# A change to a kernel

A Trainium2 kernel in raw Bass. Each change is traced through the code before it is run; then its result is given, and at the end why.

## The inputs

From the reference program:

~~~python
D_MODEL = 1024
BATCH = 1
SEQ = 256
DEPTH = 2
N_MIXERS = 3
D_FF = 2816
RMS_EPS = 1e-6
S5_WIDTH = D_MODEL
S5_GROUP = 16
S5_GROUPS = S5_WIDTH // S5_GROUP
S5_STATE = 64
S5_CHUNK = 128
S5_DT_MIN = 1e-3
S5_DT_MAX = 1e-1
SB_HEAD_DIM = 64
SB_HEADS = D_MODEL // SB_HEAD_DIM
SB_BLOCK = 128
LRU_WIDTH = D_MODEL
LRU_BLOCK_WIDTH = 256
LRU_BLOCKS = LRU_WIDTH // LRU_BLOCK_WIDTH
LRU_CONV = 4
LRU_C = 8.0
N_S5 = len(range(0, DEPTH, N_MIXERS))
N_SB = len(range(1, DEPTH, N_MIXERS))
N_LRU = len(range(2, DEPTH, N_MIXERS))
kernel_name = "hybrid_s5_stickbreak_rglru_macaron"
~~~

The reference program's inputs, by name, type and shape:

~~~text
x: float32 [1, 256, 1024]
ffn1_norm: float32 [2, 1024]
ffn1_w_in: float32 [2, 1024, 5632]
ffn1_w_out: float32 [2, 2816, 1024]
mix_norm: float32 [2, 1024]
ffn2_norm: float32 [2, 1024]
ffn2_w_in: float32 [2, 1024, 5632]
ffn2_w_out: float32 [2, 2816, 1024]
final_norm: float32 [1024]
s5_w_in: float32 [1, 1024, 1024]
s5_lam_re: float32 [1, 64, 64]
s5_lam_im: float32 [1, 64, 64]
s5_log_dt: float32 [1, 64]
s5_b_re: float32 [1, 64, 64, 16]
s5_b_im: float32 [1, 64, 64, 16]
s5_c_re: float32 [1, 64, 16, 64]
s5_c_im: float32 [1, 64, 16, 64]
s5_d: float32 [1, 1024]
s5_w_out: float32 [1, 1024, 2048]
sb_w_qkv: float32 [1, 1024, 3072]
sb_w_out: float32 [1, 1024, 1024]
lru_w_in: float32 [0, 1024, 2048]
lru_conv_w: float32 [0, 4, 1024]
lru_conv_b: float32 [0, 1024]
lru_w_a: float32 [0, 4, 256, 256]
lru_b_a: float32 [0, 4, 256]
lru_w_x: float32 [0, 4, 256, 256]
lru_b_x: float32 [0, 4, 256]
lru_lambda: float32 [0, 1024]
lru_w_out: float32 [0, 1024, 1024]
~~~

## The kernel

This version passes the check below. Parts that the changes do not touch are left out, as marked.

~~~python
import math
from contextlib import ExitStack
import concourse.bass as bass
from concourse import mybir
F32, F32R, BF16, I32 = mybir.dt.float32, mybir.dt.float32r, mybir.dt.bfloat16, mybir.dt.int32
ALU = mybir.AluOpType
ACT = mybir.ActivationFunctionType
P = 128
SEQ = 256
D = 1024
DF = 2816
KB = D // P
NF = DF // P
EPS = 1e-6
RAW = 3
RING = 4
FFN_UNITS = 3 * NF
S5_IN, S5_OUT = KB, 2 * KB
FFN_BASE = [0, FFN_UNITS + S5_IN + S5_OUT]
S5_BASE = FFN_UNITS
FFN_BASE += [FFN_BASE[1] + FFN_UNITS]
ATT_BASE = FFN_BASE[2] + FFN_UNITS
FFN_BASE += [ATT_BASE + 4 * KB]
UNITS = FFN_BASE[3] + FFN_UNITS
BODY = 4
PREP_TURNS = range(2, NF)
TURNS = (NF - 2) // BODY
WIDE_TURNS = BODY * TURNS - 1
assert (NF - 2) % BODY == 0 and (3 * BODY) % RAW == 0 and (3 * BODY) % RING == 0
STEP_ARRAYS, S5_ARRAYS = 4, 5
GROUP, STATE = 16, 64
PAIRS = 32
CH = 2 * GROUP
STEPS = 4
CHUNKS = SEQ // STEPS
QUARTERS = 4
# ... lines 37 to 43 stand in the diff
assert 2 ** len(ROTATIONS) == CHUNKS
HEAD = 64
NEG = -1e30
# ... lines 47 to 52 left out
def trunk(nc, x_in, gains, wstream, lam_re, lam_im, log_dt, b_re, b_im, c_re, c_im, skip, out):
    with ExitStack() as ctx:
        def sb(name, shape, dt=F32):
            return ctx.enter_context(nc.sbuf_tensor(name, shape, dt))
        def sem(name):
            return ctx.enter_context(nc.semaphore(name))
# ... lines 59 to 63 left out
        g_hi, g_lo = g_both[:, 0], g_both[:, 1]
        h_hi = sb("h_hi", [P, 2, SEQ], F32R)
        h_lo = sb("h_lo", [P, 2, SEQ], F32R)
        tmp = sb("tmp", [P, 2, 4, SEQ])
# ... lines 68 to 74 left out
        par = sb("par", [P, 20, PAIRS])
        par_i = sb("par_i", [P, PAIRS], I32)
        skip_col = sb("skip_col", [P, BLOCKS])
        with nc.sbuf_tensor("low_part", [P, 4096], F32) as low:
# ... lines 79 to 81 left out
        with nc.sbuf_tensor("s5_memory", [P, 26 * 1024], F32) as arena:
            pass
        state_in = [low[:, :].rearrange("p (a s) -> p a s", a=PAIRS),
                    arena[:, 0:4096].rearrange("p (a s) -> p a s", a=PAIRS)]
        toep = arena[:, 4096:8192].rearrange("p (a s) -> p a s", a=PAIRS)
        state_out = arena[:, 8192:16384].rearrange("p (r a s) -> p r a s", r=2, a=PAIRS)
        b_pow = arena[:, 16384:24576].rearrange("p (r a s) -> p r a s", r=2, a=PAIRS)
        c_zero = arena[:, 24576:26624].rearrange("p (r a s) -> p r a s", r=2, a=PAIRS)
        b_raw = arena[:, 0:1024].rearrange("p (r a h) -> p r a h", r=2, a=PAIRS)
        c_raw = arena[:, 1024:2048].rearrange("p (r a h) -> p r a h", r=2, a=PAIRS)
        dense = [arena[:, 4096 + 2048 * k:6144 + 2048 * k].rearrange("p (a j h) -> p a j h", a=PAIRS, j=STEPS)
                 for k in range(2)]
        powers = arena[:, 2048:2560].rearrange("p (w j r a) -> p w j r a", w=2, j=STEPS, r=2)
        pool_par = arena[:, 2560:2816].rearrange("p (k w r a) -> p k w r a", k=2, w=2, r=2)
        skip_diag = ssq[:, 0:BLOCKS * CH].rearrange("p (k c) -> p k c", k=BLOCKS)
        rot = arena[:, 16384:20480].rearrange("p (r a c) -> p r a c", r=2, a=PAIRS)
        rho = arena[:, 20480:22528].rearrange("p (a c) -> p a c", a=PAIRS)
        u = arena[:, 22528:24576].rearrange("p (a c) -> p a c", a=PAIRS)
        rot_tmp = arena[:, 24576:26624].rearrange("p (r a c) -> p r a c", r=2, a=PAIRS)
        state_im = arena[:, 24576:25600].rearrange("p (k a c) -> p k a c", k=2, a=QP)
        own_u = arena[:, 25600:26624].rearrange("p (k t n) -> p k t n", k=2, t=2)
        mod = tmp[:, :, :, :].rearrange("p a b t -> p (a b t)").rearrange("p (k n) -> p k n", k=4)
        v = sb("v", [P, 2, D])
# ... lines 105 to 108 left out
        sp_hi = sb("sp_hi", [P, 2, 384], F32R)
        sp_lo = sb("sp_lo", [P, 2, 384], F32R)
# ... lines 111 to 114 left out
        big = sb("big", [P, P])
        r_col = sb("r_col", [P, 2])
        ident_b = sb("ident_b", [P, P], BF16)
        big_b = sb("big_b", [P, P], BF16)
        squares_out = sb("squares_out", [P, KB, SEQ])
        g_out = sb("g_out", [P, KB, SEQ])
        acc = ctx.enter_context(nc.psum_tensor("acc", [P, 4, 512], F32))
        gu = ctx.enter_context(nc.psum_tensor("gu", [P, 2, 512], F32))
        mx = ctx.enter_context(nc.psum_tensor("mx", [P, 2, 512], F32))
        raw_in = [sem(f"raw_in{s}") for s in range(RAW)]
        hi_ready, lo_ready, unit_done = sem("hi_ready"), sem("lo_ready"), sem("unit_done")
        x_loaded = [sem(f"x_loaded{h}") for h in range(KB // 2)]
        first_half = [sem(f"first_half{unit}") for unit in range(2)]
        half_hi, half_lo, ones_ready = sem("half_hi"), sem("half_lo"), sem("ones_ready")
        gain_loaded, s5_loaded, steps_loaded = sem("gain_loaded"), sem("s5_loaded"), sem("steps_loaded")
        x_ready, ghi_ready, g_ready = sem("x_ready"), sem("ghi_ready"), sem("g_ready")
        sq_ready, sq_added = sem("sq_ready"), sem("sq_added")
        sum_ready, rstd_ready = sem("sum_ready"), sem("rstd_ready")
        root_ready = sem("root_ready")
        acc_ready = sem("acc_ready")
        gu_scaled, silu_ready, h_ready = sem("gu_scaled"), sem("silu_ready"), sem("h_ready")
        low_copied, gu_summed = sem("low_copied"), sem("gu_summed")
        hhi_ready, hlo_ready = sem("hhi_ready"), sem("hlo_ready")
        const_ready, eps_ready = sem("const_ready"), sem("eps_ready")
        par_ready, par_act, par_dve = sem("par_ready"), sem("par_act"), sem("par_dve")
# ... lines 140 to 146 stand in the diff
        u_ready, inflow_done, inflow_read = sem("u_ready"), sem("inflow_done"), sem("inflow_read")
        v_scanned, state_ready = sem("v_scanned"), sem("state_ready")
        y_done, z_ready, z_turned = sem("y_done"), sem("z_ready"), sem("z_turned")
        m_hi_ready, m_ready = sem("m_hi_ready"), sem("m_ready")
        sg_ready, mix_read = sem("sg_ready"), sem("mix_read")
        rcol_done, rcol_ready, v_ready = sem("rcol_done"), sem("rcol_ready"), sem("v_ready")
        att_const, qk_ready, logits_done = sem("att_const"), sem("qk_ready"), sem("logits_done")
        az_ready, ez_ready, ln_ready = sem("az_ready"), sem("ez_ready"), sem("ln_ready")
        sp_ready, arg_done = sem("sp_ready"), sem("arg_done")
        wts_ready, o_done = sem("wts_ready"), sem("o_done")
        dve_step, pool_step = sem("dve_step"), sem("pool_step")
        xg_ready, y_ready, stored = sem("xg_ready"), sem("y_ready"), sem("stored")
# ... lines 159 to 161 left out
        def turned_z(q):
            return acc[:, q, :].rearrange("p (j t c) -> p t c j", j=STEPS, t=2)
        def two_squares(p):
            return tmp[:, p % 2, 0:2, :].rearrange("p k t -> p (k t)")
# ... lines 166 to 170 left out
            return (state_in[k // 8][:, 4 * (k % 8):4 * (k % 8) + 4, :],
                    mx[:, k % 2, :].rearrange("p (a s) -> p a s", a=4))
        def out_bank(cb):
# ... lines 174 to 179 stand in the diff
        def slot(ring, unit):
            return unit % ring
        @block.sync
        def _(sp):
            def load(unit, s, turn):
                if turn is not None:
                    sp.wait_ge(lo_ready, turn)
# ... lines 187 to 190 left out
            for h in range(2):
                half = slice(D // 2 * h, D // 2 * (h + 1))
# ... lines 193 to 212 left out
            for h in range(KB // 2):
                sp.wait_ge(y_ready, h + 1)
                sp.dma_start(out[:, 2 * h:2 * h + 2, :], g_out[:, 2 * h:2 * h + 2, :]).then_inc(stored, 16)
            sp.wait_ge(stored, 16 * (KB // 2))
        @block.scalar
        def _(act):
            def split_hi(unit, s_raw, s_ring, known=None):
                act.wait_ge(raw_in[s_raw], 16 * (known if known is not None else unit // RAW + 1))
                if not isinstance(unit, int) or unit >= RING:
                    act.wait_ge(unit_done, unit - RING + 1)
                act.activation(w_hi[:, s_ring, :], raw[:, s_raw, :], ACT.Copy).then_inc(hi_ready, 1)
            def split_after(done):
                if done + RING < UNITS:
                    n = done + RING
                    split_hi(n, n % RAW, n % RING)
            def silu(n, f):
                act.wait_ge(gu_scaled, NF * n + f + 1)
# ... lines 230 to 236 stand in the diff
                    act.wait_ge(eps_ready, 1)
                else:
                    act.wait_ge(rstd_ready, n)
                act.activation(rstd[:, :], mx[:, 1, 0:SEQ], ACT.Sqrt, scale=1.0 / D,
                               bias=eps[:, :]).then_inc(root_ready, 1)
            def root_by_steps(n):
                act.wait_ge(sum_ready, n + 1)
                for j in range(STEPS):
                    rows = slice(CH * j, CH * (j + 1))
# ... lines 246 to 249 left out
            def ffn_first(n, norm_index):
                root(norm_index)
                split_after(FFN_BASE[n])
                silu(n, 0)
                round_h(n, 0)
                split_after(FFN_BASE[n] + 1)
            def ffn_second(n):
                g = gate_unit(FFN_BASE[n], 1)
                split_after(g)
                silu(n, 1)
# ... lines 260 to 291 stand in the diff
                ffn_turn(n, last)
            def scaled_block(n, d):
                if n == 0:
                    act.wait_ge(x_loaded[d // 2], 16)
                    act.wait_ge(gain_loaded, 16)
                else:
                    act.wait_ge(x_ready, KB * (n - 1) + d + 1)
                act.activation(g_hi[:, d, :], x[:, d, :], ACT.Copy,
                               scale=gain[:, n, d:d + 1]).then_inc(ghi_ready, 1)
            def squared_pair(n, p):
                two = x[:, 2 * p:2 * p + 2, :].rearrange("p k t -> p (k t)")
                if p == 0:
                    if n:
                        act.wait_ge(sum_ready, n)
                    dst = ssq[:, :]
                else:
                    if p == 3:
                        act.wait_ge(sq_added, 3 * n + 1)
                    dst = two_squares(p)
                act.activation(dst, two, ACT.Square).then_inc(sq_ready, 1)
# ... lines 312 to 315 left out
            def norm(n):
                for d in range(KB):
                    norm_block(n, d)
# ... lines 319 to 322 left out
            def s5_angles():
                pr = lambda k: par[:, k, :]
# ... lines 325 to 327 left out
            def read_turned(k):
                act.wait_ge(turned, k + 1)
                act.activation(*turned_state(k), ACT.Copy).then_inc(turned_read, 1)
            def read_kernels(half):
                act.wait_ge(zeroed, 1)
                act.wait_ge(kernels_done, half + 1)
                for a in range(2):
                    for j in range(STEPS):
                        last = act.activation(*toep_block(half, a, j), ACT.Copy)
                last.then_inc(toep_act, 1)
# ... lines 338 to 348 stand in the diff
                split_after(g0 + 1)
                round_h(0, f)
                if 0 <= early < 8:
                    read_turned(early + 1)
                if 8 <= late < 16:
                    read_turned(late + 1)
                split_after(g0 + 2)
            def s5_mixer():
                b = S5_BASE
                def inputs(q):
                    act.wait_ge(unit_done, b + 2 * q + 2)
                    if q == 0:
                        act.wait_ge(rot_ready, 1)
                    if q >= 2:
                        act.wait_ge(u_moved, q - 1)
                    act.activation(own_u[:, q % 2].rearrange("p t (j c) -> p t c j", j=STEPS),
                                   acc[:, q, :].rearrange("p (t c j) -> p t c j", t=2, j=STEPS),
                                   ACT.Copy).then_inc(u_copied, 1)
# ... lines 367 to 383 left out
                def round_z(q):
                    act.wait_ge(z_turned, q + 1)
                    act.activation(m_hi[:, 2 * q:2 * q + 2, :].rearrange("p t (c j) -> p t c j", j=STEPS),
                                   turned_z(q), ACT.Copy).then_inc(m_hi_ready, 2)
# ... lines 388 to 395 left out
                for cb in range(KB):
# ... lines 397 to 399 left out
                    act.wait_ge(unit_done, b + KB + 2 * cb + 2)
# ... lines 401 to 404 left out
            def attention():
# ... lines 406 to 442 left out
                for cb in range(KB):
# ... lines 444 to 453 left out
                    act.activation(m_hi[:, cb, :], acc[:, cb % 2, 0:SEQ], ACT.Copy).then_inc(m_hi_ready, 1)
# ... lines 455 to 464 left out
            for h in range(2):
                half = slice(D // 2 * h, D // 2 * (h + 1))
                for unit in range(2):
                    act.wait_ge(raw_in[unit] if h else first_half[unit], 16)
                    act.activation(w_hi[:, unit, half], raw[:, unit, half],
                                   ACT.Copy).then_inc(hi_ready if h else half_hi, 1)
                    pair = 2 * h + unit
                    scaled_block(0, 2 * pair)
                    scaled_block(0, 2 * pair + 1)
                    if pair:
                        squared_pair(0, pair - 1)
            split_hi(2, 2, 2)
            act.wait_ge(steps_loaded, 16 * STEP_ARRAYS)
            act.activation(par[:, 3, :], par[:, 2, :], ACT.Exp).then_inc(par_act, 1)
            squared_pair(0, 3)
# ... lines 480 to 482 left out
            s5_angles()
            ffn_second(0)
# ... lines 485 to 494 stand in the diff
                ffn_first(n, (2, 3, 5)[n - 1])
                ffn_second(n)
# ... lines 497 to 502 stand in the diff
            last_squares()
            root(6)
        @block.vector
        def _(dve):
            count = [0]
            def step(ins):
                count[0] += 1
                ins.then_inc(dve_step, 1)
                dve.wait_ge(dve_step, count[0])
            def split_lo(n):
                dve.wait_ge(hi_ready, n + 1)
                dve.tensor_tensor(w_lo[:, n % RING, :], raw[:, n % RAW, :], w_hi[:, n % RING, :].bitcast(F32),
                                  ALU.subtract).then_inc(lo_ready, 1)
            def split_after(done):
                if done + RING < UNITS:
                    split_lo(done + RING)
            def scale_gu(m, wait_units):
                dve.wait_ge(unit_done, wait_units)
                dve.tensor_tensor(tmp[:, m, 0:2, :], gu[:, m, :].rearrange("p (r t) -> p r t", r=2),
                                  rstd[:, :].unsqueeze(1).broadcast_to([P, 2, SEQ]), ALU.mult).then_inc(gu_scaled, 1)
            def hidden_high(m, n_f):
# ... lines 524 to 537 stand in the diff
                split_after(FFN_BASE[n])
                hidden(0, NF * n + 1)
                split_after(FFN_BASE[n] + 1)
            def ffn_second(n):
                g = gate_unit(FFN_BASE[n], 1)
                split_after(g)
                scale_gu(1, g + 2)
                hidden(1, NF * n + 2)
                split_after(g + 1)
            def sum_gu(m, n_wide, n_f):
                dve.wait_ge(low_copied, n_wide)
                dve.tensor_tensor(tmp[:, m, 0:2, :], (mx, gu)[m][:, :, 0:SEQ], tmp[:, m, 2:4, :],
                                  ALU.add).then_inc(gu_summed, 1)
                dve.wait_ge(gu_summed, n_wide)
                dve.tensor_tensor(tmp[:, m, 0:2, :], tmp[:, m, 0:2, :],
                                  rstd[:, :].unsqueeze(1).broadcast_to([P, 2, SEQ]), ALU.mult).then_inc(gu_scaled, 1)
            def ffn_turn(n, i):
                base = FFN_BASE[n]
                for m in range(BODY):
# ... lines 557 to 566 stand in the diff
                            dve.wait_ge(hi_ready, 3 * BODY * i + (n0 + 1))
                            dve.tensor_tensor(w_lo[:, n0 % RING, :], raw[:, n0 % RAW, :],
                                              w_hi[:, n0 % RING, :].bitcast(F32),
                                              ALU.subtract).then_inc(lo_ready, 1)
                        if k == 1 and not last_turn(m, i):
                            hidden(m % 2, f1)
            def ffn_loop(n, first, last):
                with dve.Fori(first, last) as i:
# ... lines 575 to 580 left out
            def low_part(n, d):
                dve.wait_ge(ghi_ready, KB * n + d + 1)
                dve.scalar_tensor_tensor(g_lo[:, d, :], x[:, d, :], gain[:, n, d:d + 1], g_hi[:, d, :].bitcast(F32),
                                         ALU.mult, ALU.subtract).then_inc(g_ready, 1)
            def ffn_update(n, bank):
                if bank < 3:
                    dve.wait_ge(acc_ready, 3 * n + bank + 1)
                else:
                    dve.wait_ge(unit_done, FFN_BASE[n] + FFN_UNITS)
                two = x[:, 2 * bank:2 * bank + 2, :].rearrange("p k t -> p (k t)")
                dve.scalar_tensor_tensor(two, acc[:, bank, :], 0.5, two, ALU.mult, ALU.add).then_inc(x_ready, 2)
            def norm(n, layer):
                for bank in range(5):
                    if bank < 4:
                        ffn_update(layer, bank)
                    if bank:
                        dve.wait_ge(x_ready, KB * (n - 1) + 2 * bank)
                        low_part(n, 2 * bank - 2)
                        low_part(n, 2 * bank - 1)
            def s5_product(k):
# ... lines 601 to 615 left out
                else:
                    dve.tensor_tensor(mine, mine, other, (ALU.subtract, ALU.add)[(r + w) % 2]).then_inc(dense_ready, 1)
            def s5_rotation(k, r):
# ... lines 619 to 621 left out
                l_re, l_im = (par[:, i, :].unsqueeze(2).broadcast_to([P, PAIRS, n]) for i in ROTATIONS[k])
# ... lines 623 to 628 left out
                step(dve.tensor_tensor(rot[:, r, :, n:2 * n], t[0], t[1], (ALU.subtract, ALU.add)[r]))
# ... lines 630 to 633 left out
                    for j in range(STEPS):
                        last = dve.tensor_copy(*toep_block(half, a, j))
                last.then_inc(toep_dve, 1)
# ... lines 637 to 642 stand in the diff
                scale_gu(f % 2, g0 + 2)
                if KERNEL_TURN < f <= KERNEL_TURN + 2:
                    read_kernels(f - KERNEL_TURN - 1)
                if 0 <= f - FIRST_ROTATED < 4:
                    if f == FIRST_ROTATED:
                        dve.wait_ge(rot_started, 1)
                    s5_rotation(SMALL_ROTATIONS + (f - FIRST_ROTATED) // 2, (f - FIRST_ROTATED) % 2)
                    if f == FIRST_ROTATED + 3:
# ... lines 651 to 657 stand in the diff
                    if p > 1:
                        dve.wait_ge(sq_added, 3 * n + p - 1)
                    dve.tensor_tensor(ssq[:, :], ssq[:, :], two_squares(p), ALU.add).then_inc(sq_added, 1)
# ... lines 661 to 664 left out
            def s5_scale_u(q):
                dve.wait_ge(u_moved, q + 1)
                dve.tensor_tensor(u[:, QP * q:QP * (q + 1), :], acc[:, q, :].rearrange("p (a c) -> p a c", a=QP),
                                  rstd_step[:, :].unsqueeze(1).broadcast_to([P, QP, CHUNKS]),
# ... lines 669 to 672 left out
            def s5_scan(q):
                dve.wait_ge(inflow_done, q + 1)
                if q:
                    dve.wait_ge(state_ready, q)
# ... lines 677 to 682 stand in the diff
                dve.tensor_tensor(mod[:, 0:2, :], flow[:, :, :], both, ALU.mult).then_inc(rotated, 1)
                dve.tensor_tensor(mod[:, 2, :], flow[:, 0, :], sin, ALU.mult)
                dve.tensor_tensor(mod[:, 3, :], flow[:, 1, :], cos, ALU.mult).then_inc(inflow_read, 1)
# ... lines 686 to 688 left out
                dve.tensor_tensor(mod[:, 3, :], mod[:, 3, :], mod[:, 2, :], ALU.subtract).then_inc(turned_back, 1)
# ... lines 690 to 693 left out
            def s5_state(q):
                both, cos, sin = tables(q)
                real = u[:, QP * q:QP * (q + 1), :]
                each = lambda k: mod[:, k, :].rearrange("p (a c) -> p a c", a=QP)[:, :, 0:CHUNKS - 1]
# ... lines 698 to 708 left out
                dve.tensor_tensor(state_im[:, q % 2, :, 1:CHUNKS], each(1), each(2), ALU.add).then_inc(state_ready, 1)
            def s5_low(q):
                dve.wait_ge(m_hi_ready, 2 * q + 2)
                m = (t[:, 2 * q:2 * q + 2, :].rearrange("p t (c j) -> p t c j", j=STEPS) for t in (m_lo, m_hi))
                lo, hi = m
# ... lines 714 to 716 left out
            def s5_mixer():
# ... lines 718 to 743 left out
                for cb in range(KB):
# ... lines 745 to 751 left out
                    dve.tensor_tensor(x[:, cb, :], x[:, cb, :], tmp[:, cb % 2, 3, :], ALU.add).then_inc(x_ready, 1)
# ... lines 753 to 756 left out
            def attention():
# ... lines 758 to 765 left out
                def scale_qk(cb):
                    dve.wait_ge(unit_done, b + KB + 2 * cb + 2)
# ... lines 768 to 771 left out
                def softplus(cb):
# ... lines 773 to 777 left out
                    dve.tensor_tensor(sp_lo[:, :, :], sp_[:, :, :], sp_hi[:, :, :].bitcast(F32),
                                      ALU.subtract).then_inc(sp_ready, 1)
                def low_o(cb):
                    dve.wait_ge(m_hi_ready, KB + cb + 1)
                    dve.tensor_tensor(m_lo[:, cb, :], acc[:, cb % 2, 0:SEQ], m_hi[:, cb, :].bitcast(F32),
                                      ALU.subtract).then_inc(m_ready, 1)
# ... lines 784 to 801 left out
                for cb in range(KB):
                    dve.wait_ge(unit_done, b + 3 * KB + cb + 1)
# ... lines 804 to 810 left out
            for h in range(2):
                half = slice(D // 2 * h, D // 2 * (h + 1))
                for unit in range(2):
                    dve.wait_ge(hi_ready if h else half_hi, unit + 1)
                    dve.tensor_tensor(w_lo[:, unit, half], raw[:, unit, half], w_hi[:, unit, half].bitcast(F32),
                                      ALU.subtract).then_inc(lo_ready if h else half_lo, 1)
# ... lines 817 to 821 left out
            dve.wait_ge(par_ready, 1)
            dve.reciprocal(par[:, 11, :], par[:, 18, :]).then_inc(par_dve, 1)
            ffn_second(0)
# ... lines 825 to 832 stand in the diff
                ffn_first(n, (2, 3, 5)[n - 1])
                ffn_second(n)
                ffn_loop(n, 0, TURNS - 1)
                if n < 3:
                    norm(n + 2, n)
                split_after(FFN_BASE[n] + FFN_UNITS - 2)
                split_after(FFN_BASE[n] + FFN_UNITS - 1)
                if n == 2:
                    attention()
            for bank in range(4):
                ffn_update(3, bank)
            for d in range(KB):
                dve.wait_ge(x_ready, 5 * KB + d + 1)
                dve.tensor_scalar(g_out[:, d, :], x[:, d, :], gain[:, 6, d:d + 1], None, ALU.mult).then_inc(xg_ready, 1)
# ... lines 847 to 853 left out
        def _(pe):
            def three(dst, unit_slot, cols, hi, lo, start, stop, check=False):
                a, b_ = w_hi[:, unit_slot, cols], w_lo[:, unit_slot, cols]
                pe.matmul(dst, a, hi, start=start, stop=False, skip_group_check=check)
                pe.matmul(dst, a, lo, start=False, stop=False, skip_group_check=check)
                return pe.matmul(dst, b_, hi, start=False, stop=stop, skip_group_check=check)
            def column_unit(dst, s, kbs=range(KB)):
                for kb in kbs:
                    last = three(dst, s, slice(P * kb, P * kb + P), g_hi[:, kb, :], g_lo[:, kb, :],
                                 kb == 0, kb == KB - 1)
                if kbs[-1] == KB - 1:
                    last.then_inc(unit_done, 1)
            def wide_unit(bank, s):
                for kb in range(KB):
                    cols = slice(P * kb, P * kb + P)
                    pe.matmul(bank.rearrange("p (r t) -> p r t", r=2), w_hi[:, s, cols], g_both[:, :, kb, :],
                              start=kb == 0, stop=False, skip_group_check=True)
                    last = pe.matmul(bank[:, 0:SEQ], w_lo[:, s, cols], g_hi[:, kb, :], start=False, stop=kb == KB - 1,
                                     skip_group_check=True)
                last.then_inc(unit_done, 1)
            def two_units(bank, n, ready, first, hi, lo, kbs=range(KB)):
                for kb in kbs:
                    if kb == 0:
                        pe.wait_ge(lo_ready, n + 2)
                    pe.wait_ge(ready, first + kb + 1)
                    for r in range(2):
                        mm = three(bank[:, SEQ * r:SEQ * (r + 1)], (n + r) % RING, slice(P * kb, P * kb + P),
# ... lines 881 to 892 stand in the diff
                pe.matmul(mx[:, 1, 0:SEQ], ones[:, :], ssq[:, 0:SEQ], start=True, stop=False)
                mm = pe.matmul(mx[:, 1, 0:SEQ], ones[:, :], ssq[:, SEQ:2 * SEQ], start=False, stop=True)
                mm.then_inc(sum_ready, 1)
# ... lines 896 to 904 left out
            def ffn_first(n, norm_index):
                if n:
                    pe.wait_ge(gu_scaled, NF * n)
# ... lines 908 to 914 left out
                else:
                    for pair in range(KB // 2):
                        for r in range(2):
                            pe.wait_ge(lo_ready if pair >= 2 else half_lo, r + 1)
                            for kb in (2 * pair, 2 * pair + 1):
                                pe.wait_ge(g_ready, kb + 1)
                                mm = three(gu[:, 0, SEQ * r:SEQ * (r + 1)], r, slice(P * kb, P * kb + P),
                                           g_hi[:, kb, :], g_lo[:, kb, :], kb == 0 and r == 0, kb == KB - 1,
                                           check=True)
                            if pair == KB // 2 - 1:
                                mm.then_inc(unit_done, 1)
# ... lines 926 to 928 left out
            def ffn_second(n):
                g = gate_unit(FFN_BASE[n], 1)
                if n:
                    pe.wait_ge(gu_scaled, NF * n)
# ... lines 933 to 936 left out
                pe.wait_ge(lo_ready, g + 1)
                column_unit(gu[:, 1, 0:SEQ], g % RING)
                pe.wait_ge(lo_ready, g + 2)
                column_unit(gu[:, 1, SEQ:2 * SEQ], (g + 1) % RING)
                pe.wait_ge(lo_ready, g + 3)
                pe.wait_ge(hlo_ready, NF * n + 1)
                down_unit((g + 2) % RING, 0, first=True)
            def ffn_turn(n, i):
                base = FFN_BASE[n]
                for m in range(BODY):
                    g0 = gate_unit(base, 2 + m)
# ... lines 948 to 970 stand in the diff
                    pe.wait_ge(padded, 2)
                elif k == 8:
# ... lines 973 to 975 left out
                elif k == 9:
# ... lines 977 to 983 left out
                mm.then_inc(turned, 1)
# ... lines 985 to 1003 left out
                mm.then_inc(kernels_done, 1)
            def prep_turn(f):
# ... lines 1006 to 1011 stand in the diff
                    turn(early)
                if 8 <= late < 16:
                    turn(late)
                if f == KERNEL_TURN:
                    kernels(0)
                pe.wait_ge(lo_ready, g0 + 2)
                column_unit(gu[:, f % 2, SEQ:2 * SEQ], (g0 + 1) % RING)
                if 0 <= early < 8:
                    turn(early + 1)
                if 8 <= late < 16:
# ... lines 1022 to 1030 stand in the diff
                    for j in range(STEPS):
                        dst = acc[CH * j:CH * (j + 1), q, :].rearrange("p (t i c) -> p t i c", t=2, i=4)[:, :, i, :]
                        src = own_u[:, q % 2, :, CHUNKS * j:CHUNKS * (j + 1)]
                        mm = pe.matmul(dst, ident[:, CH * i:CH * (i + 1)], src, start=True, stop=True)
                mm.then_inc(u_moved, 1)
            def s5_inflow(q):
# ... lines 1037 to 1039 left out
                bank = (gu, mx)[q % 2]
                for a in range(QP):
                    for r in range(2):
                        for g2 in range(2):
                            half = slice(STATE * g2, STATE * (g2 + 1))
# ... lines 1045 to 1073 left out
            def value_gate(cb, kbs, passes, first=False, last=False):
                n = S5_BASE + KB + 2 * cb
                for kb in kbs:
# ... lines 1077 to 1079 left out
                    if kb == kbs[0]:
                        pe.wait_ge(lo_ready if "lo*hi" in passes else hi_ready, n + 2)
                    for r in range(2):
# ... lines 1083 to 1088 left out
                        if last and kb == kbs[-1]:
                            mm.then_inc(unit_done, 1)
            def s5_mixer():
                b = S5_BASE
                def project(k, kbs=range(KB)):
                    pe.wait_ge(lo_ready, b + k + 1)
# ... lines 1095 to 1122 left out
                early, late = range(4), range(4, KB)
# ... lines 1124 to 1133 left out
                for cb in range(2, KB):
                    n = b + KB + 2 * cb
                    pe.wait_ge(mix_read, cb - 1)
                    for r in range(2):
                        pe.wait_ge(lo_ready, n + r + 1)
                        output_unit(gu[:, cb % 2, SEQ * r:SEQ * (r + 1)], (n + r) % RING)
            def output_unit(dst, s):
# ... lines 1141 to 1143 left out
                mm.then_inc(unit_done, 1)
            def attention():
                b = ATT_BASE
                for kb in range(KB):
                    pe.wait_ge(lo_ready, b + kb + 1)
# ... lines 1149 to 1160 left out
                    mm.then_inc(unit_done, 1)
# ... lines 1162 to 1168 left out
                def project(cb, r):
                    n = b + KB + 2 * cb + r
                    pe.wait_ge(lo_ready, n + 1)
# ... lines 1172 to 1218 left out
                def first_outputs(pair, kbs):
                    n = b + 3 * KB + 2 * pair
                    pe.wait_ge(lo_ready, n + 2)
# ... lines 1222 to 1224 left out
                    for kb in kbs:
                        pe.wait_ge(m_ready, KB + kb + 1)
                        for r in range(2):
                            mm = three(out_bank(2 * pair + r), (n + r) % RING, slice(P * kb, P * kb + P),
                                       m_hi[:, kb, :], m_lo[:, kb, :], kb == 0, kb == KB - 1, check=True)
                            if kb == KB - 1:
                                mm.then_inc(unit_done, 1)
# ... lines 1232 to 1258 left out
                for cb in range(4, KB):
                    n = b + 3 * KB + cb
                    pe.wait_ge(lo_ready, n + 1)
# ... lines 1262 to 1286 left out
        def _(pool):
            count = [0]
            def step(ins):
                count[0] += 1
                ins.then_inc(pool_step, 1)
                pool.wait_ge(pool_step, count[0])
            def norm(n):
                for p in range(1, KB // 2):
                    pool.wait_ge(sq_ready, 4 * n + p + 1)
                    if p > 1:
                        pool.wait_ge(sq_added, 3 * n + p - 1)
                    pool.tensor_tensor(ssq[:, :], ssq[:, :], two_squares(p), ALU.add).then_inc(sq_added, 1)
# ... lines 1299 to 1301 left out
            def s5_rates():
# ... lines 1303 to 1307 left out
                tt(par[:, 18, :], par[:, 18, :], par[:, 19, :], ALU.add).then_inc(par_ready, 1)
# ... lines 1309 to 1383 left out
            def s5_tables():
                pool.wait_ge(kernels_done, 2)
                wide = lambda k, n: par[:, k, :].unsqueeze(2).broadcast_to([P, PAIRS, n])
                step(pool.memset(rot[:, 0, :, 0:1], 1.0))
                step(pool.memset(rot[:, 1, :, 0:1], 0.0))
                for k in range(SMALL_ROTATIONS):
# ... lines 1390 to 1394 left out
                    step(pool.tensor_tensor(t[1], im, l_im, ALU.mult))
                    step(pool.tensor_tensor(rot[:, 0, :, n:2 * n], t[0], t[1], ALU.subtract))
                    step(pool.tensor_tensor(t[0], im, l_re, ALU.mult))
# ... lines 1398 to 1406 stand in the diff
                step(pool.memset(neg[:, 1, :], -1.0))
                step(pool.memset(big[:, :], 0.0))
                step(pool.affine_select(out=neg[:, 0, :], in_=neg[:, 1, :], compare_op=ALU.is_ge, fill=0.0, base=0,
# ... lines 1410 to 1433 left out
            pool.wait_ge(rot_ready, 1)
            pool.memset(state_im[:, :, :, 0:1], 0.0).then_inc(state_cleared, 1)
            norm(2)
            attention_masks()
            for n in (3, 4, 5):
                norm(n)
def lay_out(a):
# ... lines 1441 to 1443 left out
    def put(block):
        stream[at[0]] = block
        at[0] += 1
    def columns(w, c):
        put(w[:, P * c:P * (c + 1)].reshape(KB, P, P).transpose(1, 0, 2).reshape(P, D))
    def ffn(w_in, w_out):
# ... lines 1450 to 1458 stand in the diff
    for c in range(KB):
        columns(a["s5_w_out"][0], c)
        columns(a["s5_w_out"][0], KB + c)
# ... lines 1462 to 1464 left out
    for k in range(KB):
        put(qkv[P * k:P * (k + 1), 2 * D:])
# ... lines 1467 to 1507 left out
~~~

## The check

Each version is built for the chip and then run in the instruction-level simulator with its race detector on. The run must end, and the outputs must be finite and agree with the reference within bounds. A version can fail by a data race, a semaphore race, a deadlock, NaN or inf, wrong values, a read of memory that it has not written, or a refusal by the build. The simulator fills memory that was never written with NaN and refuses most reads of bytes that still belong to an earlier tile.

## Change 1, to the kernel above

~~~diff
--- before.py
+++ after.py
@@ -37,7 +37,7 @@
 QP = PAIRS // QUARTERS
 PAIR_ORDER = (0, 4, 1, 5, 2, 6, 3, 7)
 BLOCKS = PAIRS // 4
-FIRST_PRODUCT, FIRST_TURNED, KERNEL_TURN, LATE_TURNED, FIRST_ROTATED = 3, 7, 15, 18, 18
+FIRST_PRODUCT, FIRST_TURNED, KERNEL_TURN, LATE_TURNED, FIRST_ROTATED = 3, 7, 15, 18, 17
 SMALL_ROTATIONS = 4
 WARM_UP = 12
 ROTATIONS = [(0, 1), (2, 3), (4, 5), (6, 7), (8, 9), (10, 11)]
@@ -140,7 +140,7 @@
         powers_ready, dense_ready, padded = sem("powers_ready"), sem("dense_ready"), sem("padded")
         turned, turned_read, kernels_done = sem("turned"), sem("turned_read"), sem("kernels_done")
         toep_act, toep_dve = sem("toep_act"), sem("toep_dve")
-        rot_started, rot_ready = sem("rot_started"), sem("rot_ready")
+        rot_started, rot_ready, decay_ready = sem("rot_started"), sem("rot_ready"), sem("decay_ready")
         u_copied, u_moved, turned_back = sem("u_copied"), sem("u_moved"), sem("turned_back")
         rotated, unrotated, state_cleared = sem("rotated"), sem("unrotated"), sem("state_cleared")
         zeroed, skip_ready, own_done = sem("zeroed"), sem("skip_ready"), sem("own_done")
@@ -174,6 +174,8 @@
             return (gu, mx)[cb // 2 % 2][:, cb % 2, 0:SEQ]
         def z_banks(cb):
             return acc[:, 2:4, 0:384] if cb % 2 else mx[:, :, 0:384]
+        def h_slot(m):
+            return (h_hi[:, m, :], h_lo[:, m, :]) if m < 2 else (g_hi[:, KB - 1, :], g_lo[:, KB - 1, :])
         def last_turn(m, i):
             return isinstance(i, int) and i == TURNS - 1 and m == BODY - 1
         block = ctx.enter_context(nc.Block())
@@ -230,7 +232,8 @@
                 act.activation(tmp[:, f % 2, 2, :], tmp[:, f % 2, 0, :], ACT.Silu).then_inc(silu_ready, 1)
             def round_h(n, f):
                 act.wait_ge(h_ready, NF * n + f + 1)
-                act.activation(h_hi[:, f % 2, :], tmp[:, f % 2, 3, :], ACT.Copy).then_inc(hhi_ready, 1)
+                act.activation(h_slot(2 if f == NF - 1 else f % 2)[0], tmp[:, f % 2, 3, :],
+                               ACT.Copy).then_inc(hhi_ready, 1)
             def root(n):
                 act.wait_ge(sum_ready, n + 1)
                 if n == 0:
@@ -260,32 +263,35 @@
                 round_h(n, 1)
                 split_after(g + 1)
                 split_after(g + 2)
-            def silu_and_round(m, n_f):
+            def silu_and_round(m, n_f, slot):
                 act.wait_ge(gu_scaled, n_f)
                 act.activation(tmp[:, m, 2, :], tmp[:, m, 0, :], ACT.Silu).then_inc(silu_ready, 1)
                 act.wait_ge(h_ready, n_f)
-                act.activation(h_hi[:, m, :], tmp[:, m, 3, :], ACT.Copy).then_inc(hhi_ready, 1)
+                act.activation(h_slot(slot)[0], tmp[:, m, 3, :], ACT.Copy).then_inc(hhi_ready, 1)
             def ffn_turn(n, i):
                 base = FFN_BASE[n]
                 for m in range(BODY):
                     g0 = gate_unit(base, 2 + m)
                     f0 = NF * n + 2 + m
+                    if last_turn(m, i):
+                        silu_and_round(m % 2, BODY * i + (f0 + 1), 2)
+                        split_after(3 * BODY * i + g0)
+                        split_after(3 * BODY * i + g0 + 1)
+                        continue
                     for k in range(3):
-                        if k == 1 and not last_turn(m, i):
+                        if k == 1:
                             act.wait_ge(unit_done, 3 * BODY * i + (g0 + 2))
                             act.wait_ge(hlo_ready, BODY * i + (f0 - 1))
                             act.activation(tmp[:, m % 2, 2:4, :], (mx, gu)[m % 2][:, :, SEQ:2 * SEQ],
                                            ACT.Copy).then_inc(low_copied, 1)
-                        if k == 1 and last_turn(m, i):
-                            silu_and_round(m % 2, BODY * i + (f0 + 1))
                         n0 = g0 + k + RING
                         if not isinstance(i, int) or n0 + 3 * BODY * i < UNITS:
                             act.wait_ge(raw_in[n0 % RAW], (16 * 3 * BODY // RAW) * i + 16 * (n0 // RAW + 1))
                             act.wait_ge(unit_done, 3 * BODY * i + (g0 + k + 1))
                             act.activation(w_hi[:, n0 % RING, :], raw[:, n0 % RAW, :],
                                            ACT.Copy).then_inc(hi_ready, 1)
-                        if k == 1 and not last_turn(m, i):
-                            silu_and_round(m % 2, BODY * i + (f0 + 1))
+                        if k == 1:
+                            silu_and_round(m % 2, BODY * i + (f0 + 1), m % 2)
             def ffn_loop(n, first, last):
                 with act.Fori(first, last) as i:
                     ffn_turn(n, i)
@@ -338,11 +344,23 @@
             def prep_turn(f):
                 g0 = gate_unit(FFN_BASE[0], f)
                 early, late = 2 * (f - FIRST_TURNED), 8 + 2 * (f - LATE_TURNED)
+                if f == NF - 1:
+                    read_turned(late)
+                    silu(0, f)
+                    round_h(0, f)
+                    split_after(g0)
+                    read_turned(late + 1)
+                    split_after(g0 + 1)
+                    return
                 split_after(g0)
                 if 0 <= early < 8:
                     read_turned(early)
                 if 8 <= late < 16:
                     read_turned(late)
+                if late == 12:
+                    act.wait_ge(rot_started, 1)
+                    act.activation(rho[:, :, 1:CHUNKS], par[:, 19, :].unsqueeze(2).broadcast_to(
+                        [P, PAIRS, CHUNKS - 1]), ACT.Copy).then_inc(decay_ready, 1)
                 if KERNEL_TURN < f <= KERNEL_TURN + 2:
                     read_kernels(f - KERNEL_TURN - 1)
                 silu(0, f)
@@ -485,10 +503,8 @@
             for f in PREP_TURNS:
                 prep_turn(f)
             act.preload_act_table(ACT.Sqrt)
-            for d in range(KB):
-                scaled_block(1, d)
-            for p in range(KB // 2):
-                squared_pair(1, p)
+            norm(1)
+            split_after(FFN_BASE[0] + FFN_UNITS - 2)
             split_after(FFN_BASE[0] + FFN_UNITS - 1)
             s5_mixer()
             for n in (1, 2, 3):
@@ -497,6 +513,7 @@
                 ffn_loop(n, 0, TURNS - 1)
                 if n < 3:
                     norm(n + 2)
+                split_after(FFN_BASE[n] + FFN_UNITS - 2)
                 split_after(FFN_BASE[n] + FFN_UNITS - 1)
                 if n == 2:
                     attention()
@@ -524,14 +541,14 @@
                 dve.wait_ge(gu_scaled, n_f)
                 dve.wait_ge(silu_ready, n_f)
                 dve.tensor_tensor(tmp[:, m, 3, :], tmp[:, m, 2, :], tmp[:, m, 1, :], ALU.mult).then_inc(h_ready, 1)
-            def hidden_low(m, n_f):
+            def hidden_low(m, n_f, slot):
+                hi, lo = h_slot(slot)
                 dve.wait_ge(h_ready, n_f)
                 dve.wait_ge(hhi_ready, n_f)
-                dve.tensor_tensor(h_lo[:, m, :], tmp[:, m, 3, :], h_hi[:, m, :].bitcast(F32),
-                                  ALU.subtract).then_inc(hlo_ready, 1)
-            def hidden(m, n_f):
+                dve.tensor_tensor(lo, tmp[:, m, 3, :], hi.bitcast(F32), ALU.subtract).then_inc(hlo_ready, 1)
+            def hidden(m, n_f, slot=None):
                 hidden_high(m, n_f)
-                hidden_low(m, n_f)
+                hidden_low(m, n_f, m if slot is None else slot)
             def ffn_first(n, norm_index):
                 root(norm_index)
                 scale_gu(0, FFN_BASE[n] + 2)
@@ -557,10 +574,10 @@
                     g0 = gate_unit(base, 2 + m)
                     f1 = BODY * i + (NF * n + 2 + m + 1)
                     for k in (-1, 0, 1):
-                        if k == 1 and last_turn(m, i):
-                            scale_gu(m % 2, 3 * BODY * i + (g0 + 2))
-                            hidden(m % 2, f1)
-                        elif k == 1:
+                        if k == 0 and last_turn(m, i):
+                            scale_gu(m % 2, 3 * BODY * i + (g0 + 1))
+                            hidden(m % 2, f1, 2)
+                        elif k == 1 and not last_turn(m, i):
                             sum_gu(m % 2, BODY * i + (WIDE_TURNS * (n - 1) + m + 1), f1)
                         n0 = g0 + k + RING
                         if not isinstance(i, int) or n0 + 3 * BODY * i < UNITS:
@@ -637,6 +654,12 @@
             def prep_turn(f):
                 g0 = gate_unit(FFN_BASE[0], f)
                 split_after(g0 - 1)
+                if f == NF - 1:
+                    scale_gu(f % 2, g0 + 1)
+                    hidden(f % 2, f + 1, 2)
+                    split_after(g0)
+                    split_after(g0 + 1)
+                    return
                 split_after(g0)
                 if 0 <= f - FIRST_PRODUCT < 12:
                     s5_product(f - FIRST_PRODUCT)
@@ -651,7 +674,7 @@
                         dve.sem_inc(rot_ready, 1)
                 hidden_high(f % 2, f + 1)
                 split_after(g0 + 1)
-                hidden_low(f % 2, f + 1)
+                hidden_low(f % 2, f + 1, f % 2)
             def add_squares(n):
                 for p in range(1, KB // 2):
                     dve.wait_ge(sq_ready, 4 * n + p + 1)
@@ -677,6 +700,7 @@
                 else:
                     dve.wait_ge(hlo_ready, NF)
                     dve.wait_ge(state_cleared, 1)
+                    dve.wait_ge(decay_ready, 1)
                 flow = (gu, mx)[q % 2]
                 both, cos, sin = tables(q)
                 decay = rho[:, QP * q:QP * (q + 1), :].rearrange("p a c -> p (a c)")
@@ -825,8 +849,8 @@
             for f in PREP_TURNS:
                 prep_turn(f)
             norm(1, 0)
+            add_squares(1)
             split_after(FFN_BASE[0] + FFN_UNITS - 2)
-            add_squares(1)
             split_after(FFN_BASE[0] + FFN_UNITS - 1)
             s5_mixer()
             for n in (1, 2, 3):
@@ -881,12 +905,13 @@
                                    hi[:, kb, :], lo[:, kb, :], kb == 0 and r == 0, kb == KB - 1, check=True)
                         if kb == KB - 1:
                             mm.then_inc(unit_done, 1)
-            def down_unit(s, m, first=False, last_block=False):
+            def down_block(d, s, m, first=False, stop=False):
+                hi, lo = h_slot(m)
+                return three(acc[:, d // 2, SEQ * (d % 2):SEQ * (d % 2 + 1)], s, slice(P * d, P * d + P),
+                             hi, lo, first, stop, check=True)
+            def down_unit(s, m, first=False):
                 for d in range(KB):
-                    mm = three(acc[:, d // 2, SEQ * (d % 2):SEQ * (d % 2 + 1)], s, slice(P * d, P * d + P),
-                               h_hi[:, m, :], h_lo[:, m, :], first and d % 2 == 0, last_block, check=True)
-                    if last_block and d % 2 and d < KB - 1:
-                        mm.then_inc(acc_ready, 1)
+                    mm = down_block(d, s, m, first=first and d % 2 == 0)
                 mm.then_inc(unit_done, 1)
             def squares(n):
                 pe.wait_ge(sq_added, 3 * (n + 1))
@@ -948,23 +973,36 @@
                     f0 = NF * n + 2 + m
                     pe.wait_ge(gu_scaled, BODY * i + (f0 - 1))
                     for r in range(2):
-                        pe.wait_ge(lo_ready, 3 * BODY * i + (g0 + r + 1))
                         if last_turn(m, i):
-                            column_unit(gu[:, m % 2, SEQ * r:SEQ * (r + 1)], (g0 + r) % RING)
+                            pe.wait_ge(lo_ready, 3 * BODY * i + (g0 + r))
+                            column_unit(gu[:, m % 2, SEQ * r:SEQ * (r + 1)], (g0 + r - 1) % RING)
                         else:
+                            pe.wait_ge(lo_ready, 3 * BODY * i + (g0 + r + 1))
                             wide_unit((mx, gu)[m % 2][:, r, :], (g0 + r) % RING)
-                    pe.wait_ge(lo_ready, 3 * BODY * i + (g0 + 3))
-                    pe.wait_ge(hlo_ready, BODY * i + f0)
-                    down_unit((g0 + 2) % RING, (m + 1) % 2)
+                    if last_turn(m, i):
+                        pe.wait_ge(lo_ready, 3 * BODY * i + (g0 + 2))
+                        down_unit((g0 + 1) % RING, m % 2)
+                    elif not last_turn(m + 1, i):
+                        pe.wait_ge(lo_ready, 3 * BODY * i + (g0 + 3))
+                        pe.wait_ge(hlo_ready, BODY * i + f0)
+                        down_unit((g0 + 2) % RING, (m + 1) % 2)
             def ffn_loop(n, first, last):
                 with pe.Fori(first, last) as i:
                     ffn_turn(n, i)
                 ffn_turn(n, last)
             def ffn_tail(n):
                 g = gate_unit(FFN_BASE[n], NF - 1)
-                pe.wait_ge(lo_ready, g + 4)
-                pe.wait_ge(hlo_ready, NF * n + NF)
-                down_unit((g + 3) % RING, (NF - 1) % 2, last_block=True)
+                for bank in range(KB // 2):
+                    for k in range(2):
+                        if bank == 0:
+                            pe.wait_ge(lo_ready, g + k + 3)
+                            pe.wait_ge(hlo_ready, NF * n + NF - 1 + k)
+                        for d in (2 * bank, 2 * bank + 1):
+                            mm = down_block(d, (g + 2 + k) % RING, 2 * k, stop=k == 1)
+                        if bank == KB // 2 - 1:
+                            mm.then_inc(unit_done, 1)
+                    if bank < KB // 2 - 1:
+                        mm.then_inc(acc_ready, 1)
             def turn(k):
                 if k == 0:
                     pe.wait_ge(const_ready, 1)
@@ -1006,6 +1044,8 @@
                 g0 = gate_unit(FFN_BASE[0], f)
                 early, late = 2 * (f - FIRST_TURNED), 8 + 2 * (f - LATE_TURNED)
                 pe.wait_ge(gu_scaled, f - 1)
+                if f == NF - 1:
+                    g0 -= 1
                 pe.wait_ge(lo_ready, g0 + 1)
                 column_unit(gu[:, f % 2, 0:SEQ], g0 % RING)
                 if 0 <= early < 8:
@@ -1022,9 +1062,11 @@
                     turn(late + 1)
                 if f == KERNEL_TURN:
                     kernels(1)
+                if f == NF - 2:
+                    return
                 pe.wait_ge(lo_ready, g0 + 3)
-                pe.wait_ge(hlo_ready, f)
-                down_unit((g0 + 2) % RING, (f + 1) % 2)
+                pe.wait_ge(hlo_ready, f - (f == NF - 1))
+                down_unit((g0 + 2) % RING, (f + (f < NF - 1)) % 2)
             def s5_move(q):
                 pe.wait_ge(u_copied, q + 1)
                 for i in range(4):
@@ -1398,9 +1440,7 @@
                     step(pool.tensor_tensor(t[1], re, l_im, ALU.mult))
                     step(pool.tensor_tensor(rot[:, 1, :, n:2 * n], t[0], t[1], ALU.add))
                 pool.sem_inc(rot_started, 1)
-                pool.wait_ge(turned, 16)
-                step(pool.tensor_scalar(rho, par[:, 19, :].unsqueeze(2).broadcast_to([P, PAIRS, CHUNKS]), 1.0, None,
-                                        ALU.mult))
+                pool.wait_ge(turned, 12)
                 step(pool.memset(rho[:, :, 0:1], 0.0))
             def attention_masks():
                 pool.wait_ge(x_ready, 2 * KB)
@@ -1450,9 +1490,11 @@
         for f in range(NF):
             columns(w_in, f)
             columns(w_in, NF + f)
-            if f:
-                put(w_out[P * (f - 1):P * f])
-        put(w_out[P * (NF - 1):])
+            if f and f != NF - 2:
+                down = f - 1 - (f == NF - 1)
+                put(w_out[P * down:P * (down + 1)])
+        for down in (NF - 2, NF - 1):
+            put(w_out[P * down:P * (down + 1)])
     ffn(a["ffn1_w_in"][0], a["ffn1_w_out"][0])
     for c in range(KB):
         columns(a["s5_w_in"][0], c)
~~~

### Trace

Step 1, hunks in order.
- FIRST_ROTATED goes 18 to 17.
- `decay_ready` is added.
- `h_slot(2)` names `g_hi/g_lo[:, KB - 1, :]`.
- ACT: `round_h`, `silu_and_round`, the last turn, `prep_turn` (an f=21 branch and a rho write), interleaved `norm(1)`, and split 68 moved after the norm.
- DVE: `hidden_low` slots, last turn, prep f=21, the `decay_ready` wait, and `add_squares(1)` before split 68.
- PE: `down_block`, `down_unit`, last turn, tail in bank order, prep f=20/21.
- Pool: the rho fill is removed and the wait becomes `turned, 12`.
- `lay_out`: the order of w_out blocks.

Step 2, stream order. With NF=22, units relative to the base are: f=19 takes 56, 57 and down18 = 58. f=20 takes 59, 60 and no down. f=21 takes 61, 62 and `down = 21-1-1 = 19` = 63. Then down20 = 64 and down21 = 65. The total is 44+20+2 = 66 = FFN_UNITS.

Step 3, PE last turn (i=4, m=3). g0 evaluates to base+62. r=0 waits `lo_ready` g0 = 62, so unit 61 is split, and slot `(g0 + r - 1)` is 61. r=1 takes 62. `down_unit((g0 + 1) % RING, m % 2)` takes unit 63 with h slot 1, and f=19 is odd. m=2 falls through both branches, so down19 is not issued twice. m=1 still issues down18. In the Fori, `last_turn` is False, so every turn keeps its down.

Step 4. Does down19 lack an order after h_lo of f=19? Its `hlo_ready` wait is gone in the loop version. DVE program order is: f=19 k=1 split 61, `hidden` for 19, f=20 k=-1 split 62, k=0 split 63. PE waits `lo_ready` 64, whose increment comes from split 63, two DVE instructions behind that h_lo write. The Trainium skill says VectorE is strict FIFO with a pipeline drain between operations; its stale-read warning concerns an immediate same-engine reader without a semaphore. Here the reader waits for the completion of a later instruction. h_hi is covered because DVE waited `hhi_ready` before h_lo. The prep version keeps `hlo_ready, f - 1 = 20`.

Step 5, tail. g=62. Bank 0 waits `lo_ready` 65 and 66, and `hlo_ready` NF*n+21 and +22. Slots are 64 and 65; h slots are `2 * k` = 0 (f=20, even) and 2 (f=21). Banks 0 to 2 each increment `acc_ready` once, after k=1. Bank 3 increments `unit_done` at k=0 and k=1, giving 65 and 66. `ffn_update(bank 3)` waits FFN_UNITS. The counts agree, and no start flag is set here, so sums are kept.

Step 6. Can ACT overwrite g_hi[7] while PE reads it? The last reader is unit 62. DVE's `scale_gu(..., g0 + 1)` waits 63 finished units, then raises `gu_scaled` to 22. ACT's silu waits for that and the round follows. DVE writes g_lo[7] after `hhi_ready` 22. The next norm writes block 7 only after x_ready of bank 3, which needs `unit_done` 66, so every tail read has ended. f=19 keeps h slot 1 until unit 63, and f=21 no longer writes that slot.

Step 7, split counts. ACT at f=20 makes 63, 64, 65 with waits 60, 61, 62. The last turn makes 66 and 67 with waits 63 and 64. After the norm come 68 and 69. DVE makes 62, 63, 64 at f=20; 65, 66, 67 at f=21; then 68, 69. None is missing or doubled. Cycle test: split 65 needs unit 61, which needs lo 62 (made at f=19) and `gu_scaled` 20. DVE's split 65 follows `hidden(20)`, which needs silu(20), issued by ACT before split 65. `scale_gu(21)` needs unit 62, hence lo 63, already made at f=20. DVE split 66 needs ACT after its round, which needs `h_ready` 22, raised before that split. The chain advances.

Step 8, PSUM. f=20 wide uses mx, last read for f=18 and guarded by `gu_scaled` NF*n+19. f=21 uses gu bank 1 after `gu_scaled` 20 (f=19). `low_copied` still totals 19 per layer.

Step 9, prep f=20 and 21. PE f=20: units 59 and 60 with turns 12 and 13, then return. f=21: g0=61, unit 61, turn 14, unit 62, turn 15, lo 64, and down19 in slot 63 with h slot 1. ACT f=21 reads turn 14, then silu, round, split 66, turn 15, split 67. Turn 14 follows unit 61 and has no need of ACT's silu. DVE f=21 takes split 65, `scale_gu(…, 63)`, hidden, 66, 67. This progresses. Rotations now run at f=17 to 20, four of them, with `rot_ready` at 20, so the early return at 21 drops none.

Step 10. Is `rot_started` reachable at f=17? The pool waits `kernels_done` 2, issued by PE in f=15, then runs its own steps. Nothing printed makes it wait for f=17.

Step 11, rho. rho is arena 20480:22528. b_pow r=1 starts at 20480 with 128 columns per pair, so rho covers pairs 0 to 15. `turned_state` gives k=8..11 those pairs. The pool's 12 turned suffices if the matmul sources follow the same mapping; those source lines are left out. ACT has waited turned 13 and `rot_started`, so it is later than both. Column 0 (pool) and columns 1:64 (ACT) are disjoint. par 19 was read by the pool after `rot_started` with no writer between, so it exists by then. Operands are fp32 in SBUF with a stride-0 broadcast input, a form ScalarE may read.

Step 12. Does the scan see both rho writers? `decay_ready` covers ACT. The pool's memset is a waited step before its `state_cleared` increment, which DVE also awaits. An earlier `rot_ready` frees 24576:26624 sooner, but the remaining turns concern b_pow, ending at 24576.

Step 13, norm(1). `norm_block` is left out. squared_pair 3 waits `sq_added` 4, which DVE raises after its norm, needing ghi 16. It reads blocks 6 and 7, so it belongs after scaled_block(7), and no cycle appears. Its tmp[1] writes follow x_ready, hence f=21's h_lo read. DVE's split 68 now follows `add_squares(1)`, whose squares ACT emits before its own split 68.

Step 14, weighing. No fault has surfaced. The riskiest access is PE's read of h_lo for f=19 without `hlo_ready`, closed by `pe.wait_ge(lo_ready, 3 * BODY * i + (g0 + 2))` on a later DVE instruction. Next is rho over b_pow after 12 turns, which rests partly on unseen source lines. The forecast is a pass.

Verdict before the run: it passes the check (chance of passing: 80 in 100).

### Result

The version passed the check.

## Why change 1 passed

A near version read memory that it had not written, or went out of bounds:

~~~text
RuntimeError: Attempt to read data for sbuf tensor s5_memory (id: 27) accessed memory that's potentially conflicting with
  - g_out (line 56, 
~~~

From that version to this one (the hunks that bear on the fault; 5 others are left out):

~~~diff
--- before.py
+++ after.py
@@ -118,5 +119,4 @@
         squares_out = sb("squares_out", [P, KB, SEQ])
         g_out = sb("g_out", [P, KB, SEQ])
-        rho = g_out[:, :, :].rearrange("p k t -> p (k t)").rearrange("p (a c) -> p a c", a=PAIRS)
         acc = ctx.enter_context(nc.psum_tensor("acc", [P, 4, 512], F32))
         gu = ctx.enter_context(nc.psum_tensor("gu", [P, 2, 512], F32))
@@ -697,4 +701,5 @@
                     dve.wait_ge(hlo_ready, NF)
                     dve.wait_ge(state_cleared, 1)
+                    dve.wait_ge(decay_ready, 1)
                 flow = (gu, mx)[q % 2]
                 both, cos, sin = tables(q)
~~~

The place most easily broken is where the decay table `rho` lies and when it is filled. `s5_memory` is opened as `as arena: pass`, so its bytes are released at once and tensors declared later, `g_out` among them, may be placed on them. The near version made `rho` a view of `g_out`. Its fill is not among the printed hunks, but the scan reads `rho`, so the fill must come before the scan, while arena views are still in use. The message names `s5_memory` as read and `g_out` as the conflict. The overlapping range is cut off, so which arena view was read is not shown; a prep-stage or S5 read is likely.

Here `rho = arena[:, 20480:22528]` keeps the table under the arena's own name, and `g_out` is written only at the end. That place has its own cost: it is `b_pow`, r = 1, pairs 0 to 15. `pool.wait_ge(turned, 12)` holds the column 0 memset. ACT's fill of columns 1 to 63 follows `read_turned(12)`, which waits for 13 turns, and `rot_started`. The scan waits `decay_ready` and `state_cleared`. That turns 8 to 11 are the last readers of those pairs fits `turned_state`, but the matmul source lines are left out.

The deciding rule, from code and message, is that a released range may be shared only while its owners' lives are apart.

On a chip. No chip run of this version is shown, and a pass in the simulator leaves that open.

The trace in hindsight. The forecast was right. Steps 11 and 12 decided the `rho` risk: range, 12 turns, both writers awaited by the scan. The trace never asked which later tensors lie over the released `s5_memory`, the hazard that the near run shows. Step 11 rested on left-out matmul sources and step 13 on the left-out `norm_block`; in the simulator the result settles both, and also the read of f=19's h_lo in step 4, ordered only through a later Vector instruction's increment.

To carry over. When a table is moved or filled earlier in a kernel that releases a range with `as arena: pass`, list every tensor declared later that may share those bytes, and check that the last read under the old name precedes the first write under the new one.
